# Out-projection weight pipeline: the third weight unit of each layer is prepared ahead into its own buffers, and the later preparations are shifted to match

A Trainium2 kernel in raw Bass, reviewed for correctness before it was run.

## The reference

~~~python
import math
import jax, jax.numpy as jnp
from jax import lax
import numpy as np
D_MODEL = 1024
BATCH = 1
SEQ = 512
DEPTH = 2
HEAD_DIM = 64
N_GROUPS = D_MODEL // HEAD_DIM
N_MEM_HEADS = 4
N_MIX_HEADS = N_GROUPS - N_MEM_HEADS
D_MIX = N_MIX_HEADS * HEAD_DIM
D_MEM = N_MEM_HEADS * HEAD_DIM
CHUNK = 128
Q_BLOCK = 128
N_MEM_TOKENS = 256
D_FF = 4 * D_MODEL
N_A_LAYERS = DEPTH - DEPTH // 2
N_B_LAYERS = DEPTH // 2
DN_ALPHA = (2 * DEPTH) ** 0.25
DN_BETA = (8 * DEPTH) ** -0.25
LN_EPS = 1e-5
kernel_name = "yoco_gmlp_fox_memory_hybrid"
def layer_norm(x, g, b):
    xf = x.astype(jnp.float32)
    mu = jnp.mean(xf, axis=-1, keepdims=True)
    var = jnp.mean(jnp.square(xf - mu), axis=-1, keepdims=True)
    y = (xf - mu) * lax.rsqrt(var + LN_EPS)
    return (y * g.astype(jnp.float32) + b.astype(jnp.float32)).astype(x.dtype)
def chunked_sgu(u, v, w_s, b_s):
    bsz, s, g, dh = v.shape
    n_chunks = s // CHUNK
    causal = jnp.tril(jnp.ones((CHUNK, CHUNK), dtype=bool))
    w = jnp.where(causal[None], w_s, jnp.zeros_like(w_s))
    vc = v.reshape(bsz, n_chunks, CHUNK, g, dh)
    mixed = jnp.einsum('gts,bnsgd->bntgd', w, vc) + b_s.T[None, None, :, :, None]
    return u * mixed.reshape(bsz, s, g, dh)
def fox_attention(q, k, v, logcum):
    bsz, s, h, dh = q.shape
    n_blk = s // Q_BLOCK
    scale = 1.0 / math.sqrt(dh)
    qb = q.reshape(bsz, n_blk, Q_BLOCK, h, dh).transpose(1, 0, 2, 3, 4)
    cb = logcum.reshape(bsz, h, n_blk, Q_BLOCK).transpose(2, 0, 1, 3)
    kpos = jnp.arange(s)
    def one_block(args):
        qi, ci, i = args
        sc = jnp.einsum('bqhd,bkhd->bhqk', qi, k).astype(jnp.float32) * scale
        sc = sc + ci[..., None] - logcum[:, :, None, :]
        qpos = i * Q_BLOCK + jnp.arange(Q_BLOCK)
        mask = kpos[None, :] <= qpos[:, None]
        sc = jnp.where(mask[None, None], sc, -jnp.inf)
        p = jax.nn.softmax(sc, axis=-1)
        return jnp.einsum('bhqk,bkhd->bqhd', p.astype(v.dtype), v)
    out = lax.map(one_block, (qb, cb, jnp.arange(n_blk)))
    return out.transpose(1, 0, 2, 3, 4).reshape(bsz, s, h, dh)
def memory_attention(qm, mk, mv):
    scale = 1.0 / math.sqrt(qm.shape[-1])
    sc = jnp.einsum('bshd,bmhd->bhsm', qm, mk).astype(jnp.float32) * scale
    p = jax.nn.softmax(sc, axis=-1)
    out = jnp.einsum('bhsm,bmhd->bshd', p.astype(mv.dtype), mv)
    return out.reshape(qm.shape[0], qm.shape[1], D_MEM)
def sq_relu_mlp(x, w_up, w_down):
    h = jnp.square(jax.nn.relu(x @ w_up))
    return h @ w_down
def setup_inputs(seed: int = 0) -> dict:
    key = jax.random.key(seed)
    ks = jax.random.split(key, 20)
    f32 = jnp.float32
    d = D_MODEL
    nrm = lambda k, shp: jax.random.normal(k, shp, f32)
    x = nrm(ks[0], (BATCH, SEQ, d))
    mem = nrm(ks[1], (BATCH, N_MEM_TOKENS, d))
    a_w_in = nrm(ks[2], (N_A_LAYERS, d, 2 * D_MIX + D_MEM)) * d ** -0.5
    a_sgu_ln_g = 1.0 + 0.02 * nrm(ks[3], (N_A_LAYERS, D_MIX))
    a_sgu_ln_b = 0.02 * nrm(ks[4], (N_A_LAYERS, D_MIX))
    a_w_s = nrm(ks[5], (N_A_LAYERS, N_MIX_HEADS, CHUNK, CHUNK)) * (0.5 * CHUNK ** -0.5)
    a_b_s = 1.0 + 0.02 * nrm(ks[6], (N_A_LAYERS, N_MIX_HEADS, CHUNK))
    kv_wk = nrm(ks[7], (d, D_MIX)) * d ** -0.5
    kv_wv = nrm(ks[8], (d, D_MIX)) * d ** -0.5 * DN_BETA
    kv_wf = nrm(ks[9], (d, N_MIX_HEADS)) * d ** -0.5
    kv_w = jnp.concatenate([kv_wk, kv_wv, kv_wf], axis=-1)
    kv_b_f = jnp.linspace(1.0, 6.0, N_MIX_HEADS, dtype=f32) + 0.01 * nrm(ks[10], (N_MIX_HEADS,))
    b_w_q = nrm(ks[11], (N_B_LAYERS, d, D_MIX + D_MEM)) * d ** -0.5
    mk = nrm(ks[12], (DEPTH, d, D_MEM)) * d ** -0.5
    mv = nrm(ks[13], (DEPTH, d, D_MEM)) * d ** -0.5 * DN_BETA
    mem_w_kv = jnp.concatenate([mk, mv], axis=-1)
    w_o = nrm(ks[14], (DEPTH, D_MIX + D_MEM, d)) * (D_MIX + D_MEM) ** -0.5 * DN_BETA
    ln_g = 1.0 + 0.02 * nrm(ks[15], (DEPTH, 2, d))
    ln_b = 0.02 * nrm(ks[16], (DEPTH, 2, d))
    w_up = nrm(ks[17], (DEPTH, d, D_FF)) * d ** -0.5
    w_down = nrm(ks[18], (DEPTH, D_FF, d)) * D_FF ** -0.5 * DN_BETA
    return {"x": x, "mem": mem, "a_w_in": a_w_in, "a_sgu_ln_g": a_sgu_ln_g,
            "a_sgu_ln_b": a_sgu_ln_b, "a_w_s": a_w_s, "a_b_s": a_b_s,
            "kv_w": kv_w, "kv_b_f": kv_b_f, "b_w_q": b_w_q, "mem_w_kv": mem_w_kv,
            "w_o": w_o, "ln_g": ln_g, "ln_b": ln_b, "w_up": w_up, "w_down": w_down}
def reference(x, mem, a_w_in, a_sgu_ln_g, a_sgu_ln_b, a_w_s, a_b_s, kv_w, kv_b_f,
              b_w_q, mem_w_kv, w_o, ln_g, ln_b, w_up, w_down):
    bsz, s, _ = x.shape
    m = mem.shape[1]
    k_sh = v_sh = logcum = None
    for layer in range(DEPTH):
        if layer < N_A_LAYERS:
            z = x @ a_w_in[layer]
            zu = jax.nn.gelu(z[..., :D_MIX])
            zv = layer_norm(jax.nn.gelu(z[..., D_MIX:2 * D_MIX]), a_sgu_ln_g[layer], a_sgu_ln_b[layer])
            qm = z[..., 2 * D_MIX:]
            mix = chunked_sgu(zu.reshape(bsz, s, N_MIX_HEADS, HEAD_DIM),
                              zv.reshape(bsz, s, N_MIX_HEADS, HEAD_DIM),
                              a_w_s[layer], a_b_s[layer]).reshape(bsz, s, D_MIX)
        else:
            if layer == N_A_LAYERS:
                kvf = x @ kv_w
                k_sh = kvf[..., :D_MIX].reshape(bsz, s, N_MIX_HEADS, HEAD_DIM)
                v_sh = kvf[..., D_MIX:2 * D_MIX].reshape(bsz, s, N_MIX_HEADS, HEAD_DIM)
                f_logit = kvf[..., 2 * D_MIX:].astype(jnp.float32) + kv_b_f.astype(jnp.float32)
                logcum = jnp.cumsum(jax.nn.log_sigmoid(f_logit), axis=1).transpose(0, 2, 1)
            j = layer - N_A_LAYERS
            z = x @ b_w_q[j]
            q = z[..., :D_MIX].reshape(bsz, s, N_MIX_HEADS, HEAD_DIM)
            qm = z[..., D_MIX:]
            mix = fox_attention(q, k_sh, v_sh, logcum).reshape(bsz, s, D_MIX)
        mkv = mem @ mem_w_kv[layer]
        mk = mkv[..., :D_MEM].reshape(bsz, m, N_MEM_HEADS, HEAD_DIM)
        mv = mkv[..., D_MEM:].reshape(bsz, m, N_MEM_HEADS, HEAD_DIM)
        mo = memory_attention(qm.reshape(bsz, s, N_MEM_HEADS, HEAD_DIM), mk, mv)
        y = jnp.concatenate([mix, mo], axis=-1) @ w_o[layer]
        x = layer_norm(DN_ALPHA * x + y, ln_g[layer, 0], ln_b[layer, 0])
        x = layer_norm(DN_ALPHA * x + sq_relu_mlp(x, w_up[layer], w_down[layer]),
                       ln_g[layer, 1], ln_b[layer, 1])
    return x
_drawn_inputs = setup_inputs
def setup_inputs(seed=0):
    import zlib
    import numpy as np
    out = dict(_drawn_inputs(seed))
    spreads = {}
    factors = {'mem': 4.469, 'a_sgu_ln_g': 28.711, 'a_sgu_ln_b': 29.714, 'a_b_s': 8.0, 'mem_w_kv': 3.627}
    for name, (base, spread) in spreads.items():
        noise = np.random.default_rng([zlib.crc32(name.encode()), seed]).standard_normal(out[name].shape)
        drawn = base * np.exp(spread * noise) if base else spread * noise
        out[name] = __import__('jax').numpy.asarray(drawn.astype(out[name].dtype))
    for name, factor in factors.items():
        out[name] = (out[name] * factor).astype(out[name].dtype)
    return out
~~~

## The kernel before

This version passed the check below.

Parts that the change does not touch are left out, as marked.

~~~python
from contextlib import ExitStack
import concourse.bass as bass
from concourse import mybir
from concourse.alu_op_type import AluOpType as ALU
ACT = mybir.ActivationFunctionType
AX = mybir.AxisListType
F32 = mybir.dt.float32
F32R = mybir.dt.float32r
P = 128
HALF = P // 2
MASKED = -1.0e37
LN_EPS = 1e-5
class Pos:
    def __init__(self, base, trip=None, step=0):
        self.base, self.trip, self.step = base, trip, step
    def at(self, off=0, mul=1):
        n = self.base * mul + off
        return n if self.trip is None else self.trip * (self.step * mul) + n
    def half(self, off=0):
        n = (self.base + off) // 2
        return n if self.trip is None else self.trip * (self.step // 2) + n
    def plus(self, off):
        return Pos(self.base + off, self.trip, self.step)
    def times(self, mul, off=0):
        return Pos(self.base * mul + off, self.trip, self.step * mul)
    @property
    def slot(self):
        return self.base % 2
def wait(engine, semaphore, value):
    if not (isinstance(value, int) and value <= 0):
        engine.wait_ge(semaphore, value)
def trunk_kernel(nc, x, mem, a_w_in, a_sgu_ln_g, a_sgu_ln_b, a_w_s, a_b_s, kv_w, kv_b_f, b_w_q,
                 mem_w_kv, w_o, ln_g, ln_b, w_up, w_down, out):
    _, T, D = x.shape
    M = mem.shape[1]
    KT = D // P
    TT = T // P
    MT = M // P
    HEADS = a_w_s.shape[1]
    PAIRS = HEADS // 2
    DMIX = HEADS * HALF
    MEMPAIRS = (D - DMIX) // P
    FF = w_up.shape[2]
    FT = FF // P // 2
    SCALE = float(HALF) ** -0.5
    ALPHA = float(2 * w_up.shape[0]) ** 0.25
    assert (T, D, M, HEADS, FF) == (512, 1024, 256, 12, 4096) and a_w_s.shape[2] == P
    B_MEM = [[0, 1, 2, 3], [26, 27, 92, 93]]
    G_MEM = [[0, 1, 2, 3], [30, 31, 82, 83]]
    B_AV = G_AV = 4
    B_AQ = G_AQ = 10
    B_AU = G_AU = 12
    B_WO, G_WO = [18, 114], [18, 104]
    B_UP = [[28, 60], [122, 154]]
    G_UP = [[32, 56], [116, 140]]
    B_DN = [[44, 76], [138, 170]]
    G_DN = [[48, 72], [132, 156]]
    B_BQ, G_BQ = 94, 84
    B_FOX, G_FOX = 96, 86
    WHOLE = [4, 6, 4]
    G_LN = [G_WO[0], G_DN[0][1], G_WO[1]]
    SPLIT_UNITS = [24, 25, 90, 91, 120, 121]
    AHEAD_UNITS = [28, 29, 94, None, 124, 125]
    EARLY_UNITS = [26, 27, 28, 29, 30, 31, 92, 93, 94, 122, 123, 124, 125]
    PART0, SQ0, ADD0 = [0, 4, 6], [0, 12, 22], [0, 9, 16]
    HT = T // 2
    STEP_A, STEP_B, STEP_FOX, STEP_LAST = 0, 2, 3, 8
    T_MEM, T_X, T_MV, T_AV, T_PAR, T_WS = [0, 39], 4, [12, 43], 13, 19, 20
    T_STEP = [23, 28]
    LATE = 4
    H_MEM, H_MV, H_WS = [0, 24], [4, 28], 5
    H_STEP = [8, 13]
    Q_MEM, Q_AQ, Q_BQ = [0, 4], 2, 6
    ctx = ExitStack()
    with ctx:
        def psum(name):
            return ctx.enter_context(nc.psum_tensor(name, [P, 512], F32))
        def sem(name):
            return ctx.enter_context(nc.semaphore(name))
        base = [(nc.sbuf_base + 63) // 64 * 64]
        def put(name, shape, dtype, offset=None):
            size = 4
            for n in shape[1:]:
                size *= n
# ... lines 85 to 127 left out
        qm = put("qm", [P, 2 * MEMPAIRS, T], F32R, top + 32 * K1)
        A0 = top + 40 * K1
        u_t = put("u_t", [P, PAIRS, T], F32, A0)
        z_nat = put("z_nat", [P, TT, DMIX], F32, A0 + 12 * K1)
        pa_hi = put("pa_hi", [P, 2, MT, T], F32R, A0 + 24 * K1)
        pa_lo = put("pa_lo", [P, 2, MT, T], F32R, A0 + 32 * K1)
        z_hi = put("z_hi", [P, 2, TT, P], F32R, A0 + 40 * K1)
        gate_even = put("gate_even", [P, 2, 2 * P], F32, A0 + 44 * K1)
        ws_hi = put("ws_hi", [P, HEADS, P], F32R, A0 + 46 * K1)
        ws_lo = put("ws_lo", [P, HEADS, P], F32R, A0 + 52 * K1)
        bs_raw = put("bs_raw", [P, HEADS, P], F32, A0 + 6 * K1)
        bs_rows = put("bs_rows", [P, HEADS, P], F32R, A0 + 58 * K1)
        g_all = put("g_all", [P, DMIX], F32, A0 + 37 * K1)
        b_all = put("b_all", [P, DMIX], F32, A0 + 64 * K1)
        z_lo = put("z_lo", [P, 2, TT, P], F32R, A0 + 64 * K1)
        memt_hi = put("memt_hi", [P, KT, M], F32R, top)
        memt_lo = put("memt_lo", [P, KT, M], F32R, top + 8 * K1)
        mem_nat = put("mem_nat", [P, MT, D], F32, top + 16 * K1)
        ws_raw = put("ws_raw", [P, HEADS, P], F32, top + 24 * K1)
        x_nat = put("x_nat", [P, TT, D], F32, top + 30 * K1)
        qs = put("qs", [P, 2, 2, T], F32R, A0)
        qc = put("qc", [P, 2, 2, T], F32R, A0 + 8 * K1)
        ks = put("ks", [P, 2, 2, T], F32R, A0 + 16 * K1)
        kc = put("kc", [P, 2, 2, T], F32R, A0 + 24 * K1)
        v_hi = put("v_hi", [P, 2, TT, P], F32R, A0 + 32 * K1)
        v_lo = put("v_lo", [P, 2, TT, P], F32R, A0 + 36 * K1)
        B0 = A0 + 40 * K1
        pb_hi = [put("pb_hi0", [P, TT + 1, T], F32R, B0), put("pb_hi1", [P, TT, TT + 1, P], F32R, B0)]
        pb_lo = [put("pb_lo0", [P, TT + 1, T], F32R, B0 + 10 * K1), put("pb_lo1", [P, TT, TT + 1, P], F32R, B0 + 10 * K1)]
# ... lines 157 to 169 left out
        f_sp = put("f_sp", [P, TT, HEADS], F32, B0 + 29 * K1 + 256)
        f_turned = put("f_turned", [P, T], F32, A0 + 4 * K1)
        tri_f = put("tri_f", [P, T], F32, A0 + 6 * K1)
        h_hi = put("h_hi", [P, FT, T], F32R, top)
        h_lo = put("h_lo", [P, FT, T], F32R, top + 32 * K1)
        L0 = top + 64 * K1
        shift = put("shift", [P, T], F32, L0)
        shift_in = put("shift_in", [P, T], F32R, L0 + 2 * K1)
        total = put("total", [P, T], F32, L0 + 4 * K1)
        total_sq = put("total_sq", [P, T], F32, L0 + 6 * K1)
        square = put("square", [P, 2, T], F32, L0 + 8 * K1)
        ln_mean = put("ln_mean", [P, TT], F32, L0 + 12 * K1)
        ln_var = put("ln_var", [P, TT], F32, L0 + 12 * K1 + 64)
        ln_sqrt = put("ln_sqrt", [P, TT], F32, L0 + 12 * K1 + 128)
        ln_rstd = put("ln_rstd", [P, TT], F32, L0 + 12 * K1 + 192)
        ln_move = put("ln_move", [P, TT], F32, L0 + 12 * K1 + 256)
        low = L0 + 12 * K1 + 512
        relu = put("relu", [P, 2, T], F32, low)
        h_raw = put("h_raw", [P, 2, T], F32, low + 4 * K1)
        mem2_nat = put("mem2_nat", [P, MT, D], F32, low)
        memt2_hi = put("memt2_hi", [P, KT, M], F32R, low + 8 * K1)
        memt2_lo = put("memt2_lo", [P, KT, M], F32R, low + 16 * K1)
        split_at = [[top + 48 * K1, top + 56 * K1], [low, low + 24 * K1 + 512], [top + 48 * K1, top + 56 * K1]]
        split_hi = [put(f"split_hi{n}{c}", [P, KT, P], F32R, split_at[n][c]) for n in range(3) for c in range(2)]
        split_lo = [put(f"split_lo{n}{c}", [P, KT, P], F32R, split_at[n][c] + 4 * K1) for n in range(3) for c in range(2)]
        y_nat = put("y_nat", [P, TT, D], F32, X0)
        late_hi = put("late_hi", [P, LATE // 2, D], F32R, X0 + 16 * K1)
        late_lo = put("late_lo", [P, LATE // 2, D], F32R, X0 + 24 * K1)
        g_out = put("g_out", [P, D], F32, L0 + 22 * K1)
        b_out = put("b_out", [P, D], F32, L0 + 26 * K1)
        y_stats = put("y_stats", [P, TT, KT, 6], F32, L0 + 30 * K1)
        y_mv = put("y_mv", [P, TT, 2], F32, L0 + 31 * K1)
        y_root = put("y_root", [P, TT], F32, L0 + 31 * K1 + 64)
        y_rstd = put("y_rstd", [P, TT], F32, L0 + 31 * K1 + 128)
        mem_in = [mem_nat, mem2_nat]
        mem_hi, mem_lo = [memt_hi, memt2_hi], [memt_lo, memt2_lo]
        proj = [psum("proj0"), psum("proj1")]
        sc = [psum("sc0"), psum("sc1")]
        tr = [psum("tr0"), psum("tr1")]
        pv = [psum("pv0"), psum("pv1")]
        rows_of = [sc, tr, pv, proj]
        stat = [sc, pv]
        w_landed = [sem("w_landed0"), sem("w_landed1")]
        w_hi_ready, w_split = sem("w_hi_ready"), sem("w_split")
        w_used = sem("w_used")
        part_done = sem("part_done")
# ... lines 216 to 243 left out
        stat_done, spread_done = sem("stat_done"), sem("spread_done")
        ln_step, ln_root = sem("ln_step"), sem("ln_root")
        bn_root, u_ready = sem("bn_root"), sem("u_ready")
        fin_scaled, fin_moved, fin_ready = sem("fin_scaled"), sem("fin_moved"), sem("fin_ready")
        y_counted, y_step, y_rooted = sem("y_counted"), sem("y_step"), sem("y_rooted")
        row_done, y_centred = sem("row_done"), sem("y_centred")
        y_done, y_stored = sem("y_done"), sem("y_stored")
        out_landed = sem("out_landed")
        def down_parts(k):
            n = k - (FT - LATE)
            if 0 <= n < LATE // 2:
                return late_hi[:, n], late_lo[:, n]
            slot = Pos(B_DN[1][1] + k).slot
            return [part[:, slot].rearrange("p k n -> p (k n)") for part in (w_hi, w_lo)]
        block = ctx.enter_context(nc.Block())
        def weights(b):
            for units in (SPLIT_UNITS, AHEAD_UNITS):
                if b.trip is None and b.base in units:
                    n = units.index(b.base)
                    return split_hi[n][:, :, :], split_lo[n][:, :, :]
            return w_hi[:, b.slot], w_lo[:, b.slot]
        def space(b):
            if b.trip is None and b.base in SPLIT_UNITS:
                return 0
            if b.trip is None and b.base in EARLY_UNITS:
                return b.base - 3
            return b.at(-1)
        def tokens(h):
            return slice(h * HT, (h + 1) * HT)
        def part_g(n, h, j):
            return Pos(G_LN[n] + WHOLE[n] + h * (KT - WHOLE[n]) + j - WHOLE[n])
        def squared(n, j, h=None):
            return SQ0[n] + j + 1 + (0 if h is None else h * (KT - WHOLE[n]))
        def added(n, j, h=None):
            return ADD0[n] + j + (0 if h is None else h * (KT - 1 - WHOLE[n]))
        def x32_tile(j):
            if j.trip is None:
                return x32[:, j.base, :]
            return x32[:, bass.ds(j.at(), 1), :].rearrange("p a t -> p (a t)")
        def gated(j, c):
            return v_tmp[:, c, 0:2 * P] if j % 2 else gate_even[:, c]
# ... lines 285 to 290 left out
        def double(s):
            return s.trip is None and s.base == STEP_B
        def step_kind(s):
            return s.plus(-STEP_FOX) if fox(s) else s
        def ahead(s):
            return s.trip is None and s.base == STEP_LAST
        def step_tile(s):
            return step_kind(s).at() if fox(s) else PAIRS + step_kind(s).at()
        def keys(s, u):
            return u % TT + 1 if fox(s) else 2 * MT if double(s) else MT
        def values_bank(s):
            return sc[1] if s is not None and double(s) else pv[0]
        def own_rows(head):
            return slice(head * HALF, (head + 1) * HALF)
# ... lines 305 to 308 left out
        def turned_places(s, u):
            head, i, n = u // TT, u % TT, keys(s, u)
            here = slice(i * P, (i + 1) * P)
            if double(s):
                return [part[:, :, :, here].rearrange("p h j t -> p (h j) t") for part in double_places(head)]
            if not fox(s):
                return [part[:, head, 0:n, here] for part in (pa_hi, pa_lo)]
            if head == 0:
                return [part[0][:, 0:n, here] for part in (pb_hi, pb_lo)]
            return [part[1][:, TT - n:TT, n, :] for part in (pb_hi, pb_lo)]
        def seen_places(s, head, j):
            if not fox(s):
                return [part[:, head, j, :] for part in (pa_hi, pa_lo)]
            if head == 0:
# ... lines 323 to 384 left out
        def _(pe):
# ... lines 386 to 445 left out
            def scores(s, u):
# ... lines 447 to 450 left out
                if fox(s):
                    c = step_kind(s).slot
                    if u == 0:
                        g = step_kind(s).times(3, G_FOX)
                        for q in (g, g.plus(1)):
                            pe.wait_ge(proj_free[q.slot], Pos(q.base, q.trip, q.step).half(2))
                        pe.wait_ge(row_ready, step_kind(s).at(1))
                        pe.wait_ge(q_copied, step_kind(s).at(2, 2))
# ... lines 459 to 524 left out
            def pair_step(s, b=None, g=None, values=None, extra=None):
                at = [0, 5, 7] if s.base in (STEP_A, STEP_B) else [0, 3, 6]
                at += [8, 11, 14, 16, 18, 19, 21, 24]
                def filler(n):
                    if b is not None:
                        c = at[n] // KT
                        project(b.plus(c), g.plus(c), x_hi, x_lo, parts=(at[n] - c * KT, at[n + 1] - c * KT))
# ... lines 532 to 534 left out
                for u in range(8):
# ... lines 536 to 538 left out
                    if u >= 2:
                        turn(s, u - 2)
                    if not ahead(s):
                        scores(s, u)
                attend(s, 0)
# ... lines 544 to 549 left out
                attend(s, 1)
                if values is not None:
                    turn_values(s, values)
            def project_two(b, g, n, between=None):
# ... lines 554 to 568 left out
                for c in range(2):
                    for k in range(KT):
                        high(c, k, 0)
                        if between and (c, k) in between:
                            between[c, k]()
                    for k in range(KT if not between else 0):
                        low(c, k, 0)
                for c in range(2 if between else 0):
# ... lines 577 to 625 left out
            def layer_sums(n, h, early):
                g = part_g(n, h, KT - 1)
                for bank, adds, sums, done, count, last_tile in (
# ... lines 629 to 635 left out
                    for t in range(TT // 2):
                        last = pe.matmul(bank[:, t:t + 1], part[:, t * P:(t + 1) * P], ones_f[:, 0:1],
                                         start=early and t == 0, stop=not early, skip_group_check=True)
                    if not early:
                        last.then_inc(stat_done, 1)
            def layer_spread(n, h):
# ... lines 642 to 660 left out
            def down_rows():
# ... lines 662 to 674 left out
                for t in range(TT):
                    late = [(n, k) for n in range(2) for k in range(FT - LATE, FT)]
                    if t == 0:
                        late.sort(key=lambda own: own[1])
                    for n, k in late:
                        pe.wait_ge(w_split, b + k + 1)
                        last = row_products(k, t, n, k == FT - 1)
# ... lines 682 to 843 left out
        def _(act):
            def prepare(b):
                if b.trip is None and b.base >= B_DN[1][1] + 2 * KT:
                    return
                act.wait_ge(w_landed[b.slot], b.half(2) * 16)
# ... lines 849 to 924 left out
            def pair_step(s, b=None, g=None, values=None, late=None):
                mixing = b is not None and s.base < STEP_B
                reading = b is not None and s.base >= STEP_B
                for u in range(8):
                    if mixing and u in (0, 3, 6):
                        prepare(b.plus(u // 3 + 1))
                    if reading and u in (0, 4, 7):
                        prepare(b.plus((u + 2) // 3 + (u == 0)))
                    if late is not None and u == 1:
                        prepare(late)
                    if ahead(s):
                        exponentials(s, u)
                    if u >= 2:
                        turned_probs(s, u - 2)
                    if not ahead(s):
                        exponentials(s, u)
                    if mixing and u in (2, 5):
                        step_projection(s, b.plus(u // 3), g.plus(u // 3), u // 3)
                    if reading and u == 2:
                        for head in range(2):
                            fox_head(b, g, 0, head)
                    if reading and u in (5, 6):
                        fox_head(b.plus(1), g.plus(1), 1, u - 5)
                attended(s, 0)
                turned_probs(s, 6)
                turned_probs(s, 7)
                if b is not None:
                    step_projection(s, b.plus(2), g.plus(2), 2)
                attended(s, 1)
                if values is not None:
                    act.wait_ge(vt_done, values.at(1))
                    act.copy(v_hi[:, values.slot], values_bank(s)[:, :].rearrange("p (t c) -> p t c", t=TT)).then_inc(vt_hi, 1)
            def squares(n, j, g):
                if j.base < 2:
                    act.wait_ge(shifted, 2 * n + j.base + 1)
                else:
                    act.wait_ge(proj_free[g.slot], g.half(2))
                    wait(act, sq_added, j.at(ADD0[n] - 1))
                act.activation(square[:, j.slot, :], x32_tile(j), ACT.Square).then_inc(sq_ready, 1)
            def part_squares(n, j, h):
                g, own = part_g(n, h, j), tokens(h)
                act.wait_ge(proj_free[g.slot], g.half(2))
                act.wait_ge(sq_added, added(n, j - 2, h if j - 2 >= WHOLE[n] else None))
                act.activation(square[:, j % 2, own], x32[:, j, own], ACT.Square).then_inc(sq_ready, 1)
            def shift_source(n, g):
                act.wait_ge(proj_free[g % 2], g // 2 + 1)
                act.copy(shift_in[:, :], x32[:, 0]).then_inc(shift_ready, 1)
# ... lines 972 to 988 left out
            def feed_forward(layer):
                for half in range(2):
# ... lines 991 to 1006 left out
                    b, n = B_DN[layer][half], 2 * layer + 1
                    if not half:
                        with act.Fori(0, KT) as i:
                            for c in range(2):
# ... lines 1011 to 1027 left out
                    for c in range(3):
                        prepare(Pos(b + 13 + c))
                    for j in range(6, KT):
                        part_squares(n, j, 0)
                    root(n, 0)
                    finish(n, 0, range(3))
                    part_squares(n, 6, 1)
                    prepare(Pos(B_MEM[1][2]))
                    finish(n, 0, range(3, 6))
                    prepare(Pos(B_MEM[1][3]))
                    part_squares(n, 7, 1)
                    finish(n, 0, range(6, KT))
                    root(n, 1)
                    memory_projection(1, 2)
                    prepare(Pos(B_BQ))
                    memory_projection(1, 3)
                    prepare(Pos(B_BQ + 1))
                    finish(n, 1, range(KT))
            def out_projection(layer):
                b, g, n = B_WO[layer], G_WO[layer], 2 * layer
                prepare(Pos(b + 2))
                shift_source(n, g)
                prepare(Pos(b + 3))
                for j in range(4):
                    if j >= 2:
                        prepare(Pos(b + j + 2))
                    squares(n, Pos(j), Pos(g + j))
                    if layer == 0 and j >= 2:
                        memory_hi(1, j - 2)
                for j in range(4, KT):
                    if j < 6:
                        prepare(Pos(b + j + 2))
                    part_squares(n, j, 0)
                    if layer == 0 and j < 6:
                        memory_hi(1, j - 2)
                root(n, 0)
                finish(n, 0, range(1))
                part_squares(n, 4, 1)
                finish(n, 0, range(1, 4))
                part_squares(n, 5, 1)
                prepare(Pos(b + 8))
                finish(n, 0, range(4, 6))
                part_squares(n, 6, 1)
                prepare(Pos(b + 9))
                part_squares(n, 7, 1)
                finish(n, 0, range(6, KT))
                root(n, 1)
            for c in range(2):
                half = slice(c * D // 2, (c + 1) * D // 2)
                act.dma_start(mem_nat[:, :, half], mem[0].rearrange("(m p) d -> p m d", p=P)[:, :, half]).then_inc(mem_landed[c], 16)
            for c in range(2):
                half = slice(c * D // 2, (c + 1) * D // 2)
# ... lines 1080 to 1127 left out
            pair_step(Pos(STEP_A), Pos(B_AU), Pos(G_AU))
            act.wait_ge(zg_ready, TT)
            for j in range(2):
                act.copy(z_hi[:, j % 2], z_nat[:, :, j * P:(j + 1) * P]).then_inc(z_hi_ready, 1)
            pair_step(Pos(STEP_A + 1), Pos(B_AU + 3), Pos(G_AU + 3))
            for j in range(PAIRS + 1):
                if j == 2:
                    prepare(Pos(B_WO[0] + 1))
                if j < PAIRS:
                    if j == 0:
                        for g in (G_WO[0] - 2, G_WO[0] - 1):
                            act.wait_ge(proj_free[g % 2], g // 2 + 1)
                    act.activation(u_t[:, j, :], u_t[:, j, :], ACT.Gelu_apprx_tanh).then_inc(u_ready, 1)
                if 0 < j < PAIRS - 1:
                    act.wait_ge(sgu_done, 2 * j)
                    act.copy(z_hi[:, (j + 1) % 2], z_nat[:, :, (j + 1) * P:(j + 2) * P]).then_inc(z_hi_ready, 1)
                for c in range(2):
                    if j:
                        act.wait_ge(sgu_gated, 2 * (j - 1) + c + 1)
                        act.copy(mix_hi[:, j - 1, c * 2 * P:(c + 1) * 2 * P], gated(j - 1, c)).then_inc(sgu_hi, 1)
            act.wait_ge(sgu_ready, 2 * PAIRS)
            act.dma_start(mem2_nat[:, :, :], mem[0].rearrange("(m p) d -> p m d", p=P)).then_inc(mem2_landed, 16)
            out_projection(0)
            prepare(Pos(28))
            memory_projection(1, 0)
            prepare(Pos(29))
            memory_projection(1, 1)
            finish(0, 1, range(KT))
            prepare(Pos(30))
            prepare(Pos(31))
            feed_forward(0)
            for c in range(MEMPAIRS):
                if c:
                    prepare(Pos(B_BQ + c + 1))
                memory_queries(Pos(B_BQ + c), Pos(G_BQ + c), c)
            memory_values(1)
            act.wait_ge(tri_set, 1)
            act.copy(tri_r[:, :], tri_f[:, :]).then_inc(tri_set, 1)
            act.wait_ge(f_step, 2)
            act.activation(f_exp[:, :, :], f_abs[:, :, :], ACT.Exp).then_inc(f_act, 1)
            act.wait_ge(f_act, 1)
# ... lines 1169 to 1181 left out
            pair_step(Pos(7), Pos(B_FOX + 15), Pos(G_FOX + 15), values=Pos(5))
            pair_step(Pos(STEP_LAST), late=Pos(B_WO[1] + 1))
            out_projection(1)
            act.dma_start(g_out[:, :], ln_g[1, 1:2, :].broadcast_to([P, D])).then_inc(out_landed, 16)
# ... lines 1186 to 1196 left out
        def _(dve):
            def rest(target, whole, hi):
                return dve.tensor_tensor(target, whole, hi.bitcast(F32), ALU.subtract)
            def prepare(b):
                if b.trip is None and b.base >= B_DN[1][1] + 2 * KT:
                    return
                dve.wait_ge(w_hi_ready, b.at(1))
# ... lines 1204 to 1275 left out
            def gate_count(i):
                dve.wait_ge(tr_free, Pos(0, i, 2).at(T_AV + 2) if i is not None else T_AV + PAIRS)
                for n in range(TT):
                    if i is None:
# ... lines 1280 to 1320 left out
            def pair_step(s, b=None, g=None, values=None, late=None):
                mixing = b is not None and s.base < STEP_B
                reading = b is not None and s.base >= STEP_B
                if ahead(s):
                    row_max(s, 0)
                for u in range(8):
                    if not ahead(s):
                        row_max(s, u)
                    if mixing and u in (0, 3, 6):
                        prepare(b.plus(u // 3 + 1))
                    if reading and u in (0, 4):
                        prepare(b.plus(u // 4 + 1))
                    if late is not None and u == 1:
                        prepare(late)
                    if ahead(s):
                        if u + 1 < 8:
                            row_max(s, u + 1)
                        normalize(s, u)
                    if u >= 2:
                        turned_probs(s, u - 2)
                    if not ahead(s):
                        normalize(s, u)
                    if s.base == STEP_A and 1 <= u <= TT:
                        gate_norm(u - 1)
                    if reading and u in (2, 3):
                        fox_query(values, g, u - 2)
                    if reading and u == 6:
                        fox_key(values, g.plus(1), 0)
                turned_probs(s, 6)
                attended(s, 0)
                turned_probs(s, 7)
                if reading:
                    prepare(b.plus(3))
                    fox_key(values, g.plus(1), 1)
                if fox(s) and values is not None:
                    cum_rows(values)
                attended(s, 1)
                if values is not None:
                    dve.wait_ge(vt_hi, values.at(1))
                    rest(v_lo[:, values.slot], values_bank(s)[:, :].rearrange("p (t c) -> p t c", t=TT),
                         v_hi[:, values.slot]).then_inc(vt_ready, 1)
            def residual(n, b, g, j, first=True, target=None):
                tile = x32_tile(j)
                dve.wait_ge(w_used, b.at(1))
                dve.scalar_tensor_tensor(out=tile if target is None else target, in0=tile, scalar=ALPHA if first else 1.0, in1=proj[g.slot][:, :],
                                         op0=ALU.mult, op1=ALU.add).then_inc(proj_free[g.slot], 1)
            def shift_tiles(n, g):
                for j in range(2):
                    dve.wait_ge(proj_free[j], g // 2 + 1)
                    dve.tensor_tensor(x32[:, j], x32[:, j], shift[:, :], ALU.subtract).then_inc(shifted, 1)
            def shifted_residual(n, b, g, j, first=True):
                tile = x32_tile(j)
# ... lines 1373 to 1426 left out
            def feed_forward(layer):
                for half in range(2):
# ... lines 1429 to 1446 left out
                    b, g, n = B_DN[layer][half], G_DN[layer][half], 2 * layer + 1
                    if not half:
                        with dve.Fori(0, KT // 2) as i:
                            for j in range(2):
# ... lines 1451 to 1468 left out
                            shifted_residual(n, Pos(b + 2 * j + 1, i, 4), Pos(g + j, i, 2), Pos(j, i, 2), False)
                    prepare(Pos(b + 13))
                    pre_shift(n, 6)
                    prepare(Pos(b + 14))
                    pre_shift(n, 7)
                    prepare(Pos(b + 15))
                    part_residual(n, b + 13, 6, 0)
                    part_residual(n, b + 15, 7, 0)
                    moments(n, 0)
                    finish(n, 0, {3: (lambda: part_residual(n, b + 13, 6, 1),)})
                    prepare(Pos(B_MEM[1][2]))
                    prepare(Pos(B_MEM[1][3]))
                    part_residual(n, b + 15, 7, 1)
                    moments(n, 1)
                    prepare(Pos(B_BQ))
                    finish(n, 1, {2: (lambda: prepare(Pos(B_BQ + 1)),)})
            def out_projection(layer):
                b, g, n = B_WO[layer], G_WO[layer], 2 * layer
                for j in range(2):
                    residual(n, Pos(b + j), Pos(g + j), Pos(j))
                    prepare(Pos(b + j + 2))
                take_shift(n)
                shift_tiles(n, g)
                for j in range(2, 4):
                    shifted_residual(n, Pos(b + j), Pos(g + j), Pos(j))
                    prepare(Pos(b + j + 2))
                    if layer == 0:
                        memory_lo(1, j - 2)
                for j in range(4, 6):
                    pre_shift(n, j)
                    prepare(Pos(b + j + 2))
                    part_residual(n, b + j, j, 0)
                    if layer == 0:
                        memory_lo(1, j - 2)
                for j in range(6, KT):
                    pre_shift(n, j)
                for j in range(6, KT):
                    part_residual(n, b + j, j, 0)
                moments(n, 0)
                finish(n, 0, {0: (lambda: part_residual(n, b + 4, 4, 1),), 4: (lambda: part_residual(n, b + 5, 5, 1),)})
                prepare(Pos(b + 8))
                part_residual(n, b + 6, 6, 1)
                prepare(Pos(b + 9))
                part_residual(n, b + 7, 7, 1)
                moments(n, 1)
            dve.memset(ones_f[:, :], 1.0).then_inc(const_r, 1)
            dve.memset(ones_r[:, :].bitcast(F32), 1.0).then_inc(const_r, 1)
            prepare(Pos(0))
            for n in range(4):
                memory_lo(0, n)
            for c in range(4):
# ... lines 1520 to 1570 left out
                    prepare(Pos(B_WO[0] + 1))
                for c in range(2):
                    if j == PAIRS:
                        break
                    dve.wait_ge(sgu_done, 2 * j + c + 1)
                    wait(dve, sgu_ready, 2 * (j - 2) + c + 1)
                    mixed = sc[c][:, :].rearrange("p (n h t) -> p n h t", n=2, h=2)
                    dve.wait_ge(u_ready, j + 1)
                    for head in range(2):
                        rows = slice(head * HALF, (head + 1) * HALF)
                        last = dve.tensor_tensor(gated(j, c)[rows].rearrange("p (n t) -> p n t", n=2), mixed[rows, :, head],
                                                 u_t[rows, j, c * 2 * P:(c + 1) * 2 * P].rearrange("p (n t) -> p n t", n=2), ALU.mult)
                    last.then_inc(sgu_gated, 1)
                if 0 < j < PAIRS - 1:
                    gate_lo(j + 1)
                for c in range(2):
                    if j:
                        cols = slice(c * 2 * P, (c + 1) * 2 * P)
                        dve.wait_ge(sgu_hi, 2 * (j - 1) + c + 1)
                        rest(mix_lo[:, j - 1, cols], gated(j - 1, c), mix_hi[:, j - 1, cols]).then_inc(sgu_ready, 1)
            out_projection(0)
            prepare(Pos(28))
            memory_keys(1, 0)
            prepare(Pos(29))
            finish(0, 1, {1: (lambda: memory_keys(1, 1),)})
            prepare(Pos(30))
            prepare(Pos(31))
            feed_forward(0)
            for c in range(MEMPAIRS):
                if c:
                    prepare(Pos(B_BQ + c + 1))
                memory_queries(Pos(G_BQ + c), Pos(Q_BQ + c), c)
            dve.wait_ge(f_done, 1)
            dve.tensor_copy(f_turned[0:HEADS, :], pv[1][0:HEADS, :]).then_inc(f_out, 1)
            memory_values(1)
            dve.wait_ge(f_done, 2)
            dve.tensor_tensor(f_log[:, :, :], pv[1][:, 0:TT * HEADS].rearrange("p (t h) -> p t h", t=TT),
                              bf_row[:, :].rearrange("p (a h) -> p a h", a=1).broadcast_to([P, TT, HEADS]), ALU.add).then_inc(f_step, 1)
            dve.wait_ge(f_step, 1)
            dve.scalar_tensor_tensor(out=f_abs[:, :, :], in0=f_log[:, :, :], scalar=-1.0, in1=f_log[:, :, :],
                                     op0=ALU.mult, op1=ALU.min).then_inc(f_step, 1)
# ... lines 1612 to 1631 left out
            pair_step(Pos(7), Pos(B_FOX + 15), Pos(G_FOX + 15), values=Pos(5))
            pair_step(Pos(STEP_LAST), late=Pos(B_WO[1] + 1))
            out_projection(1)
            finish(2, 1, {2: (lambda: prepare(Pos(B_UP[1][0] + 2)),)})
# ... lines 1636 to 1657 left out
        def _(pool):
# ... lines 1659 to 1695 left out
            def tile_there(n, j, g):
                if j.base < 2 and j.trip is None:
                    pool.wait_ge(shifted, 2 * n + j.base + 1)
                else:
                    pool.wait_ge(proj_free[g.slot], g.half(2))
            def add_tile(n, j, g):
                first = j.base == 1
                tile_there(n, j, g)
                for source, adds, sums, other in ((x32_tile(j), sum_added, total, x32[:, 0]),
                                                  (square[:, j.slot, :], sq_added, total_sq, square[:, 0])):
                    if sums is total_sq:
                        pool.wait_ge(sq_ready, j.at(SQ0[n] + 1))
                    if not first:
                        pool.wait_ge(adds, j.at(ADD0[n] - 1))
                    pool.tensor_tensor(sums[:, :], other if first else sums[:, :], source, ALU.add).then_inc(adds, 1)
# ... lines 1711 to 1760 left out
_INS = ["x", "mem", "a_w_in", "a_sgu_ln_g", "a_sgu_ln_b", "a_w_s", "a_b_s", "kv_w", "kv_b_f", "b_w_q",
        "mem_w_kv", "w_o", "ln_g", "ln_b", "w_up", "w_down"]
def kernel(**inputs):
# ... lines 1764 to 1768 left out
    for name in _INS:
        a = np.ascontiguousarray(inputs[name])
        arrays[f"in_{name}"] = a
        args.append(nc.dram_tensor(f"in_{name}", a.shape, mybir.dt.from_np(a.dtype), kind="ExternalInput").ap())
    out = nc.dram_tensor("out_y", inputs["x"].shape, F32, kind="ExternalOutput").ap()
# ... lines 1774 to 1777 left out
~~~

## The change

The change splits the third out-projection weight unit of each layer (units 20 and 116) into hi and lo parts before the projection starts, in dedicated `lead_hi`/`lead_lo` buffers laid over attention storage that is no longer needed. This frees the two-slot `w_hi`/`w_lo` ring one step earlier, so units 22 and 118 may be prepared as soon as units 18 and 114 are used. ScalarE and VectorE then run one unit further ahead through `out_projection`, and TensorE should wait less for weights.

~~~diff
--- before.py
+++ after.py
@@ -60,9 +60,10 @@
     WHOLE = [4, 6, 4]
     G_LN = [G_WO[0], G_DN[0][1], G_WO[1]]
     SPLIT_UNITS = [24, 25, 90, 91, 120, 121]
     AHEAD_UNITS = [28, 29, 94, None, 124, 125]
-    EARLY_UNITS = [26, 27, 28, 29, 30, 31, 92, 93, 94, 122, 123, 124, 125]
+    LEAD_UNITS = [20, 116]
+    EARLY_UNITS = LEAD_UNITS + [22, 118, 26, 27, 28, 29, 30, 31, 92, 93, 94, 122, 123, 124, 125]
     PART0, SQ0, ADD0 = [0, 4, 6], [0, 12, 22], [0, 9, 16]
     HT = T // 2
     STEP_A, STEP_B, STEP_FOX, STEP_LAST = 0, 2, 3, 8
     T_MEM, T_X, T_MV, T_AV, T_PAR, T_WS = [0, 39], 4, [12, 43], 13, 19, 20
@@ -191,8 +192,11 @@
         memt2_lo = put("memt2_lo", [P, KT, M], F32R, low + 16 * K1)
         split_at = [[top + 48 * K1, top + 56 * K1], [low, low + 24 * K1 + 512], [top + 48 * K1, top + 56 * K1]]
         split_hi = [put(f"split_hi{n}{c}", [P, KT, P], F32R, split_at[n][c]) for n in range(3) for c in range(2)]
         split_lo = [put(f"split_lo{n}{c}", [P, KT, P], F32R, split_at[n][c] + 4 * K1) for n in range(3) for c in range(2)]
+        lead_at = [[A0 + 28 * K1, A0 + 24 * K1], [A0, A0 + 24 * K1]]
+        lead_hi = [put(f"lead_hi{n}", [P, KT, P], F32R, lead_at[n][0]) for n in range(2)]
+        lead_lo = [put(f"lead_lo{n}", [P, KT, P], F32R, lead_at[n][1]) for n in range(2)]
         y_nat = put("y_nat", [P, TT, D], F32, X0)
         late_hi = put("late_hi", [P, LATE // 2, D], F32R, X0 + 16 * K1)
         late_lo = put("late_lo", [P, LATE // 2, D], F32R, X0 + 24 * K1)
         g_out = put("g_out", [P, D], F32, L0 + 22 * K1)
@@ -260,8 +264,11 @@
             for units in (SPLIT_UNITS, AHEAD_UNITS):
                 if b.trip is None and b.base in units:
                     n = units.index(b.base)
                     return split_hi[n][:, :, :], split_lo[n][:, :, :]
+            if b.trip is None and b.base in LEAD_UNITS:
+                n = LEAD_UNITS.index(b.base)
+                return lead_hi[n][:, :, :], lead_lo[n][:, :, :]
             return w_hi[:, b.slot], w_lo[:, b.slot]
         def space(b):
             if b.trip is None and b.base in SPLIT_UNITS:
                 return 0
@@ -947,8 +954,10 @@
                         fox_head(b.plus(1), g.plus(1), 1, u - 5)
                 attended(s, 0)
                 turned_probs(s, 6)
                 turned_probs(s, 7)
+                if late is not None:
+                    prepare(Pos(LEAD_UNITS[1]))
                 if b is not None:
                     step_projection(s, b.plus(2), g.plus(2), 2)
                 attended(s, 1)
                 if values is not None:
@@ -1044,20 +1053,20 @@
                     prepare(Pos(B_BQ + 1))
                     finish(n, 1, range(KT))
             def out_projection(layer):
                 b, g, n = B_WO[layer], G_WO[layer], 2 * layer
-                prepare(Pos(b + 2))
+                prepare(Pos(b + 3))
                 shift_source(n, g)
-                prepare(Pos(b + 3))
+                prepare(Pos(b + 4))
                 for j in range(4):
                     if j >= 2:
-                        prepare(Pos(b + j + 2))
+                        prepare(Pos(b + j + 3))
                     squares(n, Pos(j), Pos(g + j))
                     if layer == 0 and j >= 2:
                         memory_hi(1, j - 2)
                 for j in range(4, KT):
-                    if j < 6:
-                        prepare(Pos(b + j + 2))
+                    if j == 4:
+                        prepare(Pos(b + 7))
                     part_squares(n, j, 0)
                     if layer == 0 and j < 6:
                         memory_hi(1, j - 2)
                 root(n, 0)
@@ -1144,8 +1153,9 @@
                 for c in range(2):
                     if j:
                         act.wait_ge(sgu_gated, 2 * (j - 1) + c + 1)
                         act.copy(mix_hi[:, j - 1, c * 2 * P:(c + 1) * 2 * P], gated(j - 1, c)).then_inc(sgu_hi, 1)
+            prepare(Pos(LEAD_UNITS[0]))
             act.wait_ge(sgu_ready, 2 * PAIRS)
             act.dma_start(mem2_nat[:, :, :], mem[0].rearrange("(m p) d -> p m d", p=P)).then_inc(mem2_landed, 16)
             out_projection(0)
             prepare(Pos(28))
@@ -1348,8 +1358,10 @@
                         fox_key(values, g.plus(1), 0)
                 turned_probs(s, 6)
                 attended(s, 0)
                 turned_probs(s, 7)
+                if late is not None:
+                    prepare(Pos(LEAD_UNITS[1]))
                 if reading:
                     prepare(b.plus(3))
                     fox_key(values, g.plus(1), 1)
                 if fox(s) and values is not None:
@@ -1485,19 +1497,21 @@
             def out_projection(layer):
                 b, g, n = B_WO[layer], G_WO[layer], 2 * layer
                 for j in range(2):
                     residual(n, Pos(b + j), Pos(g + j), Pos(j))
-                    prepare(Pos(b + j + 2))
+                for j in range(2):
+                    prepare(Pos(b + j + 3))
                 take_shift(n)
                 shift_tiles(n, g)
                 for j in range(2, 4):
                     shifted_residual(n, Pos(b + j), Pos(g + j), Pos(j))
-                    prepare(Pos(b + j + 2))
+                    prepare(Pos(b + j + 3))
                     if layer == 0:
                         memory_lo(1, j - 2)
                 for j in range(4, 6):
                     pre_shift(n, j)
-                    prepare(Pos(b + j + 2))
+                    if j == 4:
+                        prepare(Pos(b + 7))
                     part_residual(n, b + j, j, 0)
                     if layer == 0:
                         memory_lo(1, j - 2)
                 for j in range(6, KT):
@@ -1587,8 +1601,9 @@
                     if j:
                         cols = slice(c * 2 * P, (c + 1) * 2 * P)
                         dve.wait_ge(sgu_hi, 2 * (j - 1) + c + 1)
                         rest(mix_lo[:, j - 1, cols], gated(j - 1, c), mix_hi[:, j - 1, cols]).then_inc(sgu_ready, 1)
+            prepare(Pos(LEAD_UNITS[0]))
             out_projection(0)
             prepare(Pos(28))
             memory_keys(1, 0)
             prepare(Pos(29))
~~~

## The check

The check is the build for the chip, then a run in the instruction-level simulator with its race detector on. The run must end, and the outputs must be finite and agree with the reference within bounds. The ways it can end:

A. it passes
B. a data race: two accesses to the same memory (SBUF, PSUM or DRAM) that nothing orders, a PSUM bank conflict among them
C. a semaphore race: a wait that different increments can meet, or an increment or clear that is not ordered with a wait and can change what the wait sees
D. deadlock or hang: instructions wait on each other for ever, whether the build finds the cycle, the simulator stops, or the run times out
E. NaN or inf turns up in an output or on the way
F. wrong values: finite, but they differ from the reference by more than the check allows
G. a read of memory that was never written or still holds another tile's data, or an access out of bounds
H. the build refuses the kernel: no space, an operand or instruction that the hardware rules do not allow, or a check of the builder such as low-precision accumulation
I. the chip stops the program with an error

## The review, before the run

**Ring accounting.** `space(b)` returns `b.base - 3` for the new entries.
- Unit 20 waits for `w_used >= 17` and unit 116 for 113. Both are met once the preceding projections have ended.
- Unit 22 reuses slot 0, last held by unit 18 now that 20 lives elsewhere. Its wait of 19 is exact. Unit 118 waits for 115, also exact.
- Unit 26 still waits for 23, which covers unit 22.

**Preparation order.**
- ScalarE in layer 0 prepares 20, then 21, 22, 23, 24, 25. VectorE follows the same order, so the `w_hi_ready` and `w_split` counts stay aligned.
- Layer 1 gives 114, 115, 116, then 117 to 121, on both engines.

**Deadlock.**
- VectorE now waits for unit 23 before the residual of unit 21. Unit 23 needs `w_used >= 22`, so unit 21 must be projected first. Its bank, `proj[1]`, was already released by `residual` of unit 19, so this closes.
- `prepare(Pos(b + 3))` now stands before `shift_source`, so `shift_in` is produced only after unit 19 is used. That would hang only if TensorE needed the shift inside unit 19. The TensorE code is not shown.

**Old contents of the lead buffers.**
- Layer 0 covers `pa_hi`, which TensorE finished reading in the second memory pair step.
- Layer 1 covers slot 0 of `qs` and `kc`. The last fox step is kind 5, slot 1, and `turned_probs(s, 7)` orders the writes after step 7's scores. Both are safe.

**Next contents of the lead buffers: the least trusted place.** Each buffer is 8·128·4 bytes, or 4 KiB per partition. `A0 = top + 40 * K1` and `L0 = top + 64 * K1`, so `A0 + 24 * K1` is exactly `L0`. The layer norm scratch starts there:
- `shift`: L0 to L0+2K
- `shift_in`: L0+2K to L0+4K
- `total`: L0+4K to L0+6K
- `total_sq`: L0+6K to L0+8K

So `lead_lo0` and `lead_lo1` lie on `shift` and `shift_in`, and `lead_hi0` lies on `total` and `total_sq`. All of these scratch tensors are written inside the same `out_projection` that consumes unit b+2.

With layer 0 numbers, ScalarE runs `prepare(Pos(21))`, whose `space` is 20. That proves units 0 to 19 used and says nothing about unit 20. `shift_source` then waits for `proj_free[0] >= 10`, the residual of unit 18, and executes `act.copy(shift_in[:, :], x32[:, 0])`. This overwrites k = 4..7 of `lead_lo0`. Nothing makes the copy wait for `w_used >= 21`.

Take two TensorE orders:
- Unit 20 before the shift product: TensorE reads `lead_lo0` while ScalarE writes `shift_in`, with no semaphore between them.
- Shift product first: `shift_ready` orders the copy before the read, so half the lo weights become activations. `take_shift` then writes `shift` over k = 0..3 once the shift product is done, unordered with TensorE reading unit 20. GpSimd's first `total` write, gated on `shifted`, likewise meets reads of `lead_hi0`.

Either order leaves an unordered write and read. The Trainium skill's "Trainium Architecture — The Big Picture" states that engines run independently and only semaphores order them, so program position on ScalarE protects nothing here. Layer 1 repeats the `lead_lo1` conflict; `lead_hi1` at `A0` is clear of the scratch.

**Other checks.**
- The split buffers at `top + 48 * K1` to `top + 64 * K1` do not meet the lead buffers.
- `mem2_nat` starts at L0+12.5K, beyond `lead_hi0`.
- Dtypes and shapes match `w_hi`/`w_lo`. There is no new PSUM use and no unwritten read.

On a chip the corrupted weights would also give wrong values; in the check the unordered access comes first, in layer 0's out projection.

Chances: A 12%, B 76%, C 1%, D 4%, E 1%, F 4%, G 1%, H 1%, I 0%.

Forecast: B

## The result

The version failed with a data race.

~~~text
RaceCondition: Single-core race (core 0)
WRITE(shift_in_132) without proper synchronization with prior op READ(lead_lo0_160) which is PE instruction #744, but this WRITE is only synchronized with PE instructions through #741.
Prior Instruction I-1476 :  PE Matmult out=[dt.float32@proj0_set:[[512, 128], [1, 512]]] in=[dt.float32r@mix_hi_82_set+3072:[[4096, 128], [1, 512]], dt.float32r@lead_lo0_160_set+768:[[1024, 128], [1, 128]]] start_tensor_calc=False stop_tensor_calc=False tile_size=(128, 128) tile_position=(0, 0) 
Current Instruction I-6012 : ACT TensorCopy wait:S[proj_free0]>=10 out=[dt.float32r@shift_in_132_set:[[512, 128], [1, 512]]] in=[dt.float32@x32_53_set:[[4096, 128], [1, 512]]]  update:S[shift_ready]++1
~~~

## The repair

A later version passed the same check. Against the failing version:

~~~diff
--- before.py
+++ after.py
@@ -187,21 +187,20 @@
         low = L0 + 12 * K1 + 512
         relu = put("relu", [P, 2, T], F32, low)
         h_raw = put("h_raw", [P, 2, T], F32, low + 4 * K1)
         mem2_nat = put("mem2_nat", [P, MT, D], F32, low)
         memt2_hi = put("memt2_hi", [P, KT, M], F32R, low + 8 * K1)
         memt2_lo = put("memt2_lo", [P, KT, M], F32R, low + 16 * K1)
         split_at = [[top + 48 * K1, top + 56 * K1], [low, low + 24 * K1 + 512], [top + 48 * K1, top + 56 * K1]]
         split_hi = [put(f"split_hi{n}{c}", [P, KT, P], F32R, split_at[n][c]) for n in range(3) for c in range(2)]
         split_lo = [put(f"split_lo{n}{c}", [P, KT, P], F32R, split_at[n][c] + 4 * K1) for n in range(3) for c in range(2)]
-        lead_at = [[A0 + 28 * K1, A0 + 24 * K1], [A0, A0 + 24 * K1]]
-        lead_hi = [put(f"lead_hi{n}", [P, KT, P], F32R, lead_at[n][0]) for n in range(2)]
-        lead_lo = [put(f"lead_lo{n}", [P, KT, P], F32R, lead_at[n][1]) for n in range(2)]
+        lead_hi = put("lead_hi", [P, KT, P], F32R, top + 32 * K1)
+        lead_lo = put("lead_lo", [P, KT, P], F32R, top + 36 * K1)
         y_nat = put("y_nat", [P, TT, D], F32, X0)
         late_hi = put("late_hi", [P, LATE // 2, D], F32R, X0 + 16 * K1)
         late_lo = put("late_lo", [P, LATE // 2, D], F32R, X0 + 24 * K1)
         g_out = put("g_out", [P, D], F32, L0 + 22 * K1)
         b_out = put("b_out", [P, D], F32, L0 + 26 * K1)
         y_stats = put("y_stats", [P, TT, KT, 6], F32, L0 + 30 * K1)
         y_mv = put("y_mv", [P, TT, 2], F32, L0 + 31 * K1)
         y_root = put("y_root", [P, TT], F32, L0 + 31 * K1 + 64)
         y_rstd = put("y_rstd", [P, TT], F32, L0 + 31 * K1 + 128)
@@ -260,20 +259,19 @@
             slot = Pos(B_DN[1][1] + k).slot
             return [part[:, slot].rearrange("p k n -> p (k n)") for part in (w_hi, w_lo)]
         block = ctx.enter_context(nc.Block())
         def weights(b):
             for units in (SPLIT_UNITS, AHEAD_UNITS):
                 if b.trip is None and b.base in units:
                     n = units.index(b.base)
                     return split_hi[n][:, :, :], split_lo[n][:, :, :]
             if b.trip is None and b.base in LEAD_UNITS:
-                n = LEAD_UNITS.index(b.base)
-                return lead_hi[n][:, :, :], lead_lo[n][:, :, :]
+                return lead_hi[:, :, :], lead_lo[:, :, :]
             return w_hi[:, b.slot], w_lo[:, b.slot]
         def space(b):
             if b.trip is None and b.base in SPLIT_UNITS:
                 return 0
             if b.trip is None and b.base in EARLY_UNITS:
                 return b.base - 3
             return b.at(-1)
         def tokens(h):
             return slice(h * HT, (h + 1) * HT)
~~~

## Which parts matter

Each of these was run through the same check:

- only the part of the repair at lines 196 to 198 (from `lead_at = [[A0 + 28 * K1, A0 + 24 * K1], [A0, A0 + 24 * K1]]`) of the failing version: was refused by the build ("IndexError: too many indices for AP: access pattern is 2-dimensional, but 3 were indexed /   line 607, in out_projection: project(b.plus(2), g.plus(2), mix_hi, mix_lo, order=out_order, parts=(0, 5)) /   line 411, in project: last = products(bank[:, 0:columns], block_terms(b, k, hi[:, k], lo[:, k]),")

## Why

**The overlap.** The new buffers are placed by `lead_at = [[A0 + 28 * K1, A0 + 24 * K1], [A0, A0 + 24 * K1]]`. Since `A0 = top + 40 * K1` and `L0 = top + 64 * K1`, the address `A0 + 24 * K1` equals `L0`. That is where the layer norm scratch begins.

A `[P, KT, P]` tensor of 4-byte elements takes 8·128·4 bytes, or 4 KiB per partition. `lead_lo0` and `lead_lo1` therefore cover L0 to L0+4K, which is exactly `shift` followed by `shift_in`. `lead_hi0` covers L0+4K to L0+8K, which is `total` and `total_sq`.

**The arithmetic of the message.** The read starts at element 768 of `lead_lo0`, and 768/128 = 6, so it is the k = 6 slab. The moving operand agrees: `mix_hi` is read at +3072, and 3072/512 = 6. In bytes the slab is 3072 to 3584. `shift_in` occupies bytes 2048 to 4096 of the same buffer, so the slab lies wholly inside it.

**The order of events in layer 0.**
- ScalarE runs `prepare(Pos(b + 3))`, unit 21, whose `space` is 20. That proves units 0 to 19 used.
- It then enters `shift_source`, whose only wait is `act.wait_ge(proj_free[g % 2], g // 2 + 1)`. With g = 18 this is `proj_free[0] >= 10`, the wait printed in the message. VectorE meets it with the residual of unit 18.
- `act.copy(shift_in[:, :], x32[:, 0])` follows. Unit 20 is the one unit stored in `lead_lo0`, and nothing makes the copy wait until TensorE has used it (`w_used >= 21`).

TensorE is therefore free to be reading unit 20 while ScalarE overwrites it. Before the change unit 20 sat in the `w_hi`/`w_lo` ring. The ring's placement is not among the printed lines, but that version passed with the same wait in `shift_source`.

**The repair.** The lines that cure it are the two placements, `lead_hi` at `top + 32 * K1` and `lead_lo` at `top + 36 * K1`. They lie on the 8 KiB of `qm`, which ends at `A0`, clear of everything from `L0` on.
- `qm` holds memory queries, whose scores are finished before either lead unit is prepared. For layer 1 they are rewritten only after `feed_forward(0)`.
- `h_lo` also covers the place, but the feed-forward follows the layer norm that needs unit 20's residual.

This is a real cure: the conflicting bytes are no longer shared, and no wait was altered.

One pair now serves both layers, because unit 20 is used long before unit 116 is prepared. The edit in `weights`, from `lead_hi[n][:, :, :]` to `lead_hi[:, :, :]`, only follows from replacing the list by one tensor. The partial run shows this. With the placement alone the build stopped with "too many indices for AP", because `lead_hi[n]` then indexed a tensor. That refusal says nothing about the race. Keeping two-entry lists, with both entries at the new addresses and `weights` unchanged, should also work (not run).

The new `prepare` positions and `EARLY_UNITS` are the same in the failing and the passing version, so they are not themselves at fault.

**Not settled.** The simulator stopped at the first conflict. That `lead_lo1` shares bytes with the scratch in layer 1, `shift` with `lead_lo0`, and `total` and `total_sq` with `lead_hi0`, follows from the addresses. Whether the writes of `shift`, `total` and `total_sq` are also unordered with the reads depends on TensorE's order, and no run shows any of these clashes. The partial run's trace shows `parts=(0, 5)` of unit b+2 projected in one call, but not where the other three parts stand relative to the shift product. That #741 is the last TensorE instruction of unit 19 fits the waits but cannot be counted out from the printed lines.

## On a chip

It could do harm on a chip. The Trainium skill's "Trainium Architecture — The Big Picture" says the engines run in parallel and are ordered only by semaphores, so the ScalarE copy can replace the k = 4 to 7 lo weights of unit 20 with activations before TensorE has read them, giving wrong sums. No chip run is shown.

## The review in hindsight

The review forecast B and named the pair of accesses that the tool reported. The deciding step was to turn both addresses into offsets from `top`: "`A0 + 24 * K1` is exactly `L0`". It did not stop at checking that the old contents of the region, `pa_hi`, were dead. It also asked who writes those bytes next.

It then checked the waits in front of that writer with numbers. Unit 21's `space` of 20 covers units 0 to 19 only, `proj_free[0] >= 10` comes from unit 18, and "Nothing makes the copy wait for `w_used >= 21`". Its range "k = 4..7 of `lead_lo0`" contains the k = 6 slab in the message.

TensorE's code was not available, so it worked through two orders. The message matches the first, "Unit 20 before the shift product", at least for the k = 6 read. Its statements about `shift`, `total` and layer 1 agree with the addresses, but no run reached them.

## What to carry to other kernels

When a buffer is laid by hand over storage called dead, write every neighbouring tensor's byte range from one common base and check both ends of its life: the last accesses of the old contents and, on each engine, the first write of the next. Offsets from two symbolic bases, here `A0` and `L0`, can meet at the same address. A unit moved out of a ring loses the ordering that the ring's slots gave it, so find the semaphore value that proves its last read and see whether each next writer of those bytes is ordered behind it.
